# A change to a kernel

A Trainium2 kernel in Tile. Each change is traced through the code before it is run; then its result is given, and at the end why.

## The inputs

From the reference program:

~~~python
D_MODEL = 1024
BATCH = 1
SEQ = 1024
DEPTH = 1
DEC_BATCH = 8
DEC_SEQ = 16
PAST_LEN = 1024
CHUNK = 64
Q_BLOCK = 128
HG_HEADS = 4
HG_DK = 128
HG_DV = 128
MLA_HEADS = 4
MLA_NOPE = 128
MLA_ROPE = 64
MLA_V = 128
Q_LORA = 384
KV_LORA = 256
ROPE_THETA = 10000.0
MLA_SCALE = (MLA_NOPE + MLA_ROPE) ** -0.5
MIX_WIDTH = HG_HEADS * HG_DV + MLA_HEADS * MLA_V
IN_WIDTH = 2 * HG_HEADS * HG_DK + 2 * HG_HEADS * HG_DV + Q_LORA + KV_LORA + MLA_ROPE
D_FF = 2816
CONV_W = 3
EPS = 1e-6
kernel_name = 'hymba_hgrn2_mla_convglu_adaln_stream_step'
_drawn_inputs = setup_inputs
def setup_inputs(seed: int = 0) -> dict:
    key = jax.random.key(seed)
    ks = jax.random.split(key, 26)
    D = D_MODEL
    L = DEPTH
    def nrm(k, shape, scale):
        return jax.random.normal(k, shape, jnp.float32) * scale
    return {
        'x_prompt': nrm(ks[0], (BATCH, SEQ, D), 1.0),
        'x_sample': nrm(ks[1], (DEC_BATCH, DEC_SEQ, D), 1.0),
        'c_prompt': nrm(ks[2], (BATCH, D), 1.0),
        'c_sample': nrm(ks[3], (DEC_BATCH, D), 1.0),
        'cache_kv_latent': nrm(ks[4], (L, DEC_BATCH, PAST_LEN, KV_LORA), 1.0),
        'cache_k_rope': nrm(ks[5], (L, DEC_BATCH, PAST_LEN, MLA_ROPE), 1.0),
        'state_hgrn': nrm(ks[6], (L, DEC_BATCH, HG_HEADS, HG_DK, HG_DV), 0.5),
        'state_ffn_conv': nrm(ks[7], (L, DEC_BATCH, CONV_W - 1, D_FF), 1.0),
        'w_ada': nrm(ks[8], (L, D, 6 * D), 0.5 * D ** -0.5),
        'b_ada': nrm(ks[9], (L, 6 * D), 0.01),
        'norm_mix_gain': 1.0 + nrm(ks[10], (L, D), 0.02),
        'w_in': nrm(ks[11], (L, D, IN_WIDTH), D ** -0.5),
        'hg_lb_logits': nrm(ks[12], (L + 1, HG_HEADS * HG_DK), 0.1),
        'hg_norm_gain': 1.0 + nrm(ks[13], (L, HG_DV), 0.02),
        'mla_q_norm_gain': 1.0 + nrm(ks[14], (L, Q_LORA), 0.02),
        'mla_kv_norm_gain': 1.0 + nrm(ks[15], (L, KV_LORA), 0.02),
        'w_uq': nrm(ks[16], (L, Q_LORA, MLA_HEADS * (MLA_NOPE + MLA_ROPE)), Q_LORA ** -0.5),
        'w_uk': nrm(ks[17], (L, KV_LORA, MLA_HEADS, MLA_NOPE), KV_LORA ** -0.5),
        'w_uv': nrm(ks[18], (L, KV_LORA, MLA_HEADS, MLA_V), KV_LORA ** -0.5),
        'w_out': nrm(ks[19], (L, MIX_WIDTH, D), MIX_WIDTH ** -0.5),
        'norm_ffn_gain': 1.0 + nrm(ks[20], (L, D), 0.02),
        'w_up': nrm(ks[21], (L, D, 2 * D_FF), D ** -0.5),
        'conv_w': nrm(ks[22], (L, CONV_W, D_FF), CONV_W ** -0.5),
        'conv_b': nrm(ks[23], (L, D_FF), 0.01),
        'w_down': nrm(ks[24], (L, D_FF, D), D_FF ** -0.5),
        'final_norm_gain': 1.0 + nrm(ks[25], (D,), 0.02),
    }
def setup_inputs(seed=0):
    import zlib
    import numpy as np
    out = dict(_drawn_inputs(seed))
    spreads = {}
    factors = {'cache_kv_latent': 5.074,
     'cache_k_rope': 8.0,
     'norm_mix_gain': 2.996,
     'hg_norm_gain': 8.0,
     'mla_q_norm_gain': 8.0,
     'mla_kv_norm_gain': 3.011,
     'w_uq': 2.827,
     'w_uk': 3.138,
     'norm_ffn_gain': 8.876,
     'conv_b': 37.322,
     'final_norm_gain': 7.757}
    for name, (base, spread) in spreads.items():
        noise = np.random.default_rng([zlib.crc32(name.encode()), seed]).standard_normal(out[name].shape)
        drawn = base * np.exp(spread * noise) if base else spread * noise
        out[name] = __import__('jax').numpy.asarray(drawn.astype(out[name].dtype))
    for name, factor in factors.items():
        out[name] = (out[name] * factor).astype(out[name].dtype)
    return out
~~~

## The kernel

This version passes the check below. Parts that the changes do not touch are left out, as marked.

~~~python
import math
from contextlib import ExitStack
import numpy as np
import concourse.bacc as bacc
import concourse.bass as bass
import concourse.tile as tile
from concourse import mybir
from concourse.bass_utils import run_bass_kernel_spmd
F32 = mybir.dt.float32
F32R = mybir.dt.float32r
U8 = mybir.dt.uint8
AF = mybir.ActivationFunctionType
ALU = mybir.AluOpType
AX = mybir.AxisListType
P = 128
DM = 1024
SEQ = 1024
NB = 8
DS = 16
NSMP = NB * DS
T = SEQ + NSMP
PAST = 1024
HH = 4
QL = 384
KVL = 256
ROPE = 64
DFF = 2816
NFF = DFF // P
# ... lines 29 to 31 left out
KT = DM // P
TG = 384
NTG = 3
NT = T // P
EXT = 2 + SEQ + NB * (DS + 2)
# ... lines 37 to 48 left out
V_GFIN = 64
V_QG = 72
V_KVG = 75
# ... lines 52 to 72 left out
def _rope_tables():
# ... lines 74 to 77 left out
    cos = np.cos(ang.astype(np.float64)).astype(np.float32)
    sin = np.sin(ang.astype(np.float64)).astype(np.float32)
    return np.tile(cos, (4, 1)), np.concatenate([-sin, sin, -sin, sin], 0)
def layout(i):
# ... lines 82 to 90 left out
    wa = g["w_ada"][0].reshape(KT, P, 6, KT, P)
# ... lines 92 to 95 left out
    def unit(a):
        return a.reshape(a.shape[0] // P, P, a.shape[1]).transpose(1, 0, 2)
    def cols(a, o, n=P):
        return unit(a[:, o:o + n])
    kp = w[:, 2688:2752]
# ... lines 101 to 114 left out
    lat = g["cache_kv_latent"][0]
# ... lines 116 to 142 left out
OUTS = {
# ... lines 144 to 150 left out
def unlayout(o):
    y = o["y"].reshape(DM, T).T
    lat = o["lat_o"].reshape(KVL, T).T
    kpe = o["kpe_o"].T
    cv = o["cv_o"].transpose(2, 3, 1, 0).reshape(9, 2, DFF)
# ... lines 156 to 168 left out
class Layer:
    def __init__(self, tc, I, O, ctx):
        self.tc, self.nc, self.I, self.O = tc, tc.nc, I, O
# ... lines 172 to 174 left out
        self.up = e(tc.tile_pool(name="up", bufs=1))
        self.pp = e(tc.tile_pool(name="pp", bufs=1, space=bass.MemoryType.PSUM))
        self.dp = e(tc.tile_pool(name="dp", bufs=1, space=bass.MemoryType.DRAM))
        self.n = 0
        self.lab = "k"
        self.bg, self.slow = [], []
    def name(self, s):
        self.n += 1
        import sys
# ... lines 184 to 190 stand in the diff
        return self.up.tile([P, n], F32, tag="t", bufs=12, name=self.name(k))
    def ps(self, tag="mm"):
        return self.pp.tile([P, 512], F32, tag=tag, bufs=4, name=self.name(tag))
# ... lines 194 to 209 stand in the diff
        nc.sync.dma_start(raw, src)
        nc.scalar.copy(hi, raw)
        (eng or nc.gpsimd).tensor_sub(lo, raw, hi.bitcast(F32))
        return hi, lo
    def w(self, shape, dt=F32):
        return self.wp.tile(list(shape), dt, tag="w", bufs=7, name=self.name("w"))
    def split(self, hi, lo, raw):
        self.nc.scalar.copy(hi, raw)
        self.nc.vector.tensor_sub(lo, raw, hi.bitcast(F32))
    def mm3(self, out, w, x, start, stop):
        mm = self.nc.tensor.matmul
        mm(out, lhsT=w[0], rhs=x[0], start=start, stop=False)
        mm(out, lhsT=w[0], rhs=x[1], start=False, stop=False)
        mm(out, lhsT=w[1], rhs=x[0], start=False, stop=stop)
    def rstd(self, r, v, l):
        nc = self.nc
        nc.scalar.activation(l, v, AF.Ln)
        nc.scalar.activation(r, l, AF.Exp, scale=-0.5)
        nc.vector.tensor_mul(l, r, r)
        nc.vector.scalar_tensor_tensor(l, v, -0.5, l, op0=ALU.mult, op1=ALU.mult)
        nc.vector.scalar_tensor_tensor(r, l, 1.5, r, op0=ALU.add, op1=ALU.mult)
    def ms(self, v, sq, n, tag="bg"):
        nc = self.nc
        w = sq.shape[-1]
        for o in range(0, w, 512):
            m = min(512, w - o)
            p = self.ps(tag)
            nc.tensor.matmul(p[:, :m], lhsT=self.ones, rhs=sq[:, o:o + m], start=True, stop=True)
            nc.vector.tensor_scalar(v[:, o:o + m], p[:, :m], 1.0 / n, EPS, op0=ALU.mult, op1=ALU.add)
    def explog(self):
        self.tc.keep_in_program_order(self.nc.scalar.preload_act_table_set("natural_log_exp_and_others"))
    def constants(self):
        nc, I = self.nc, self.I
        self.vec = self.const([P, NV])
# ... lines 244 to 260 left out
        V = self.vec
# ... lines 262 to 269 left out
        nc.scalar.activation(ea, ea, AF.Exp)
        nc.scalar.activation(eb, eb, AF.Exp)
        nc.vector.tensor_add(eb, ea, eb)
        nc.vector.reciprocal(eb, eb)
# ... lines 274 to 287 stand in the diff
                nc.tensor.matmul(
                    part[32 * j:32 * j + 32, :256], lhsT=self.sc[:, 4 * half + j], rhs=w[half][:, j],
# ... lines 290 to 296 stand in the diff
        for j, (m, i) in enumerate(ADA_BLOCKS[b]):
            bias = self.vec[:, V_BADA + 8 * m + i:V_BADA + 8 * m + i + 1]
            o = self.mod[:, m, i]
            r = res[:, 9 * j:9 * j + 9]
            if m in (SC1, SC2):
                g = (V_GMIX if m == SC1 else V_GFFN) + i
# ... lines 303 to 312 stand in the diff
        nc = self.nc
        n = min(hi, SEQ)
        if n > lo:
            nc.scalar.activation(t[:, lo:n], t[:, lo:n], AF.Identity, bias=self.mod[:, sh, kt, 0:1], scale=self.mod[:, sc, kt, 0:1])
        if hi > SEQ:
            v = t[:, SEQ:T].rearrange("p (b t) -> p b t", t=DS)
            nc.vector.tensor_mul(v, v, self.smod(sc, kt))
            nc.vector.tensor_add(v, v, self.smod(sh, kt))
    def front(self):
# ... lines 322 to 335 stand in the diff
        ws = [self.wload(I["w_in"][j], [P, KT, P], nc.vector) for j in range(2)]
        stats(0)
        wa = [self.ada_load(0)]
        load(1)
        wa.append(self.ada_load(1))
        load(2)
        h = [(self.u(dt=F32R, s="hh"), self.u(dt=F32R, s="hl")) for _ in range(KT)]
        banks = [self.ps("mm") for _ in range(4)] + [self.ps("bg") for _ in range(2)]
        def prep(kt, g):
            x = xs[kt]
            nc.gpsimd.tensor_mul(x[:, cs[g]], x[:, cs[g]], r[:, cs[g]])
            self.modulate(x, kt, SC1, SH1, TG * g, TG * g + TG)
            self.split(h[kt][0][:, cs[g]], h[kt][1][:, cs[g]], x[:, cs[g]])
# ... lines 349 to 362 stand in the diff
                stats(kt + 1)
            for g in (1, 2):
                if 0 <= kt - g < KT:
                    prep(kt - g, g)
                    mult(kt - g, g)
        self.h = h
        outs = []
        for i in range(2):
            o = self.u(s="po")
            for g in range(NTG):
                nc.scalar.copy(o[:, TG * g:TG * g + TG], banks[3 * i + g][:, :TG])
            outs.append(o)
        return outs
    def unit(self, j, scale=None, steps=3):
        nc = self.nc
        w = self.wload(self.I["w_in"][j], [P, KT, P])
        o = self.u(s="po")
        for g in range(NTG):
            c = slice(TG * g, TG * g + TG)
            p = self.ps()
            for kt in range(KT):
                hi, lo = self.h[kt]
                self.mm3(p[:, :TG], (w[0][:, kt], w[1][:, kt]), (hi[:, c], lo[:, c]), kt == 0, kt == KT - 1)
            if scale is None:
                nc.scalar.copy(o[:, c], p[:, :TG])
            else:
                nc.scalar.mul(o[:, c], p[:, :TG], scale)
            self.step(steps)
        return o
    def vpair(self, pr, steps=3):
# ... lines 393 to 395 left out
        for j in range(NT):
            p = self.ps()
            for kt in range(KT):
                hi, lo = self.h[kt]
                c = slice(P * j, P * j + P)
                w = ws[kt // 4]
                self.mm3(p[:, :256], (hi[:, c], lo[:, c]), (w[0][:, kt % 4], w[1][:, kt % 4]), kt == 0, kt == KT - 1)
            for i in range(2):
                nc.scalar.copy(vs[i][:, j], p[:, P * i:P * i + P])
            if j % 3 == 2:
                self.step(steps)
# ... lines 407 to 436 stand in the diff
                    nc.gpsimd.tensor_copy(vw(X, 0), vw(k, 0))
                    nc.vector.tensor_mul(vw(X, 1), vw(hq, 1), vw(f, 1))
                else:
                    nc.scalar.activation(vw(X, 0), vw(Sa, 0), AF.Exp)
                    nc.scalar.activation(vw(X, 1), vw(Pa, 1), AF.Exp)
                    nc.gpsimd.tensor_mul(vw(X, 0), vw(X, 0), vw(k, 0))
                    nc.vector.tensor_mul(vw(X, 1), vw(X, 1), vw(hq, 1))
# ... lines 444 to 450 left out
            pb = self.ps("bg")
# ... lines 452 to 466 left out
            if h == 0:
                nc.vector.tensor_mul(A, pv, mb)
            else:
                nc.vector.copy_predicated(A[:, :nt], mb, pv)
# ... lines 471 to 477 stand in the diff
        nc.scalar.activation(X[:, :, 1], half(Pa, 1), AF.Exp)
        nc.vector.tensor_mul(X[:, :, 0], X[:, :, 0], half(k, 0))
        nc.vector.tensor_mul(X[:, :, 1], X[:, :, 1], half(hq, 1))
        tf = half(Pa, 0)[:, :, 63:64].to_broadcast([P, 8, 64])
        ts = half(Pa, 1)[:, :, 63:64].to_broadcast([P, 8, 64])
        nc.vector.tensor_add(half(Sa, 0), half(Sa, 0), ts)
        nc.vector.tensor_add(half(Pa, 1), half(Pa, 1), tf)
        nc.scalar.activation(Pa, Pa, AF.Exp)
        nc.scalar.activation(Sa, Sa, AF.Exp)
        yield
        pb = self.ps("bg")
        for j in range(8):
            nc.tensor.matmul(pb[:64, 64 * j:64 * j + 64], lhsT=X[:, j, 0], rhs=X[:, j, 1], start=True, stop=True)
        nc.scalar.copy(AF_[:64, :8, 64:], pb[:64].rearrange("p (j t) -> p j t", t=64))
# ... lines 492 to 498 stand in the diff
            for j in range(m):
# ... lines 500 to 506 stand in the diff
                nc.tensor.matmul(pb[:, P * (j - o):P * (j - o) + P], lhsT=kn[:, j], rhs=v[:, j], start=True, stop=True)
            for j in range(o, o + 4):
                u = pb[:, P * (j - o):P * (j - o) + P]
                if j == 0:
                    nc.vector.tensor_copy(S[:, 0], u)
                else:
# ... lines 513 to 521 stand in the diff
            pb = self.ps("bg")
            nc.tensor.matmul(pb, lhsT=kn[:, 8], rhs=vb[:, o:o + 4], start=True, stop=True)
# ... lines 524 to 530 stand in the diff
            for j in range(o, o + m):
                c = slice(P * (j - o), P * (j - o) + P)
                nc.tensor.matmul(pb[:, c], lhsT=v[:, j], rhs=AF_[:, j], start=True, stop=j == 0)
                if 0 < j < 8:
                    nc.tensor.matmul(pb[:, c], lhsT=S[:, j - 1], rhs=hq[:, P * j:P * j + P], start=False, stop=True)
                elif j == 8:
                    for b in range(NB):
                        nc.tensor.matmul(
                            pb[:, P * (j - o) + DS * b:P * (j - o) + DS * b + DS], lhsT=s0[:, b],
                            rhs=hq[:, SEQ + DS * b:SEQ + DS * b + DS], start=False, stop=b == NB - 1,
                        )
# ... lines 542 to 548 stand in the diff
        nc.gpsimd.tensor_mul(gate, gate, ot)
        nc.vector.tensor_mul(ot, gate, r)
        nc.scalar.dma_start(self.mix[hd], ot)
        yield
    def phase_b(self):
        self.mix = [self.dp.tile([P, T], F32, name=self.name("mix")) for _ in range(8)]
        first = self.front()
        vs = [None] * HH
        for hd in range(HH):
            if hd == 0:
                hf, hg = first
            else:
                hf, hg = self.unit(3 * hd), self.unit(3 * hd + 1)
            hq = self.unit(3 * hd + 2, HSCALE)
            if hd % 2 == 0:
                vs[hd], vs[hd + 1] = self.vpair(hd // 2)
            self.drain()
# ... lines 566 to 619 stand in the diff
                self.split(hi, lo, raw)
                for i, j in enumerate(pr):
                    wq[j] = (hi[:, i], lo[:, i])
            w = wq[u]
            if u < 4:
                hi, lo = self.u([P, SEQ], F32R, s="qh"), self.u([P, SEQ], F32R, s="ql")
                self.q[u] = (hi, lo)
            else:
                raw = self.u(s="qr")
            for g in range(NTG):
# ... lines 630 to 667 stand in the diff
        for h in (2 * pr, 2 * pr + 1):
            hi, lo = self.u([P, SEQ], F32R, s="Kh"), self.u([P, SEQ], F32R, s="Kl")
            for o in (0, 512):
                p = self.ps()
                for c in range(2):
                    w = [a[:, c, P * h:P * h + P] for a in self.wuk]
                    self.mm3(p, w, [a[:, o:o + 512] for a in self.lats[c]], c == 0, c == 1)
                nc.scalar.copy(hi[:, o:o + 512], p)
                nc.vector.tensor_sub(lo[:, o:o + 512], p, hi[:, o:o + 512].bitcast(F32))
            K.append((hi, lo))
        V = []
# ... lines 679 to 693 left out
        for p, _ in pieces:
# ... lines 695 to 711 left out
    def scores(self, h, pj, K):
        nc, mm = self.nc, self.nc.tensor.matmul
        qh, ql = self.q[h]
        qs = self.qs[h]
        r0 = 64 * (h % 2)
        Ps = []
        for i in (2 * pj, 2 * pj + 1):
# ... lines 719 to 722 left out
            pt = self.w([P, SEQ])
# ... lines 724 to 738 left out
    def values(self, h, pj, Ps, V):
        nc = self.nc
        po = self.ps("bg")
        nk = 2 * pj + 2
        Ts = []
        for k in range(0, nk, 2):
            pb = self.ps("bg")
            last = k == nk - 2
            w = 384 if last else 512
            nc.tensor.transpose(pb[:, 0:128], Ps[0][:, P * k:P * k + P], self.ident)
            nc.tensor.transpose(pb[:, 128:256], Ps[1][:, P * k:P * k + P], self.ident)
# ... lines 750 to 756 stand in the diff
        for k in range(nk):
            vv = [a[:, k % 4, P * (h % 2):P * (h % 2) + P] for a in V[k // 4]]
            t = Ts[k // 2]
            if k == nk - 1:
                self.mm3(po[:, 128:256], vv, (t[:, 0, 256:384], t[:, 1, 256:384]), False, True)
            else:
                c = slice(256 * (k % 2), 256 * (k % 2) + 256)
                self.mm3(po[:, :256], vv, (t[:, 0, c], t[:, 1, c]), k == 0, False)
        o = self.s([P, 256])
        nc.scalar.copy(o, po[:, :256])
# ... lines 767 to 775 stand in the diff
                mm(p[:, P * h:P * h + P], lhsT=wk[:, h, P * c:P * c + P], rhs=self.qn_s[:, h], start=True, stop=True)
            for h in range(HH):
                nc.scalar.copy(ql[:, c, :, h], p[:, P * h:P * h + P].rearrange("p (b t) -> p b t", t=DS))
        ln = self.s([P, KVL])
        p = self.ps("bg")
# ... lines 781 to 787 stand in the diff
            lT, ln_ = [], []
            kp = self.u([P, PAST], s="kp")
            nc.sync.dma_start(kp, I["kpeT"][pr])
            for b in bs:
                a = [self.u([P, PAST], s="lT") for _ in range(2)]
                for c in range(2):
                    nc.sync.dma_start(a[c], I["latT"][b, :, c])
                lT.append(a)
            for b in bs:
                a = [self.u([P, 4, KVL], s="ln") for _ in range(2)]
# ... lines 798 to 804 stand in the diff
                    r = slice(64 * j, 64 * j + 64)
                    if o < PAST:
                        sl = slice(o, o + w)
                        k = [lT[j][c][:, sl] for c in range(2)] + [kp[r, sl]]
                    else:
                        sl = slice(DS * b, DS * b + DS)
                        k = [self.lat_s[:, c, sl] for c in range(2)] + [self.kp_s[r, sl]]
# ... lines 812 to 814 left out
            new = self.s([P, DS])
            pb = self.ps("bg")
# ... lines 817 to 820 left out
                ps.append(self.ps("bg"))
# ... lines 822 to 843 left out
                pb = self.ps("bg")
# ... lines 845 to 848 left out
            po = self.ps("bg")
            for k in range(NT):
                for j in range(2):
                    rhs = ln if k == 8 else ln_[j][k // 4][:, k % 4]
                    mm(po[64 * j:64 * j + 64, :KVL], lhsT=PT[:, k, 64 * j:64 * j + 64], rhs=rhs, start=k == 0, stop=k == NT - 1, tile_position=(0, 64 * j))
            ol = self.s([P, KVL])
            nc.scalar.copy(ol, po[:, :KVL])
            yield
            pb = self.ps("bg")
            for c in range(2):
                nc.tensor.transpose(pb[:, P * c:P * c + P], ol[:, P * c:P * c + P], self.ident)
            for j, b in enumerate(bs):
                for c in range(2):
                    nc.scalar.copy(olT[:, c, :, DS * b:DS * b + DS], pb[:, P * c + 64 * j:P * c + 64 * j + 64].rearrange("p (h t) -> p h t", t=DS))
            yield
        wv = self.u([P, 2, 512], s="wv")
        nc.sync.dma_start(wv, I["w_uv"])
        pb = self.ps("bg")
        for h in range(HH):
            for c in range(2):
                mm(pb[:, P * h:P * h + P], lhsT=wv[:, c, P * h:P * h + P], rhs=olT[:, c, h], start=c == 0, stop=c == 1)
        os_ = self.u([P, HH, P], s="os")
        nc.scalar.copy(os_, pb.rearrange("p (h t) -> p h t", t=P))
        for h in range(HH):
# ... lines 873 to 881 stand in the diff
            if pr == 1:
                self.bg.append(self.sample_mla())
            for i in range(2):
                h = 2 * pr + i
                for pj in range(4):
                    Ps = self.scores(h, pj, K[i])
# ... lines 888 to 892 left out
    def mixed(self, g):
        nc = self.nc
        ms = []
        for k in range(0, KT, 3):
            n = min(3, KT - k)
            raw, hi, lo = self.u([P, 3, TG], s="mr"), self.u([P, 3, TG], F32R, s="mh"), self.u([P, 3, TG], F32R, s="ml")
# ... lines 899 to 903 left out
    def proj_out(self, g, ms):
        nc = self.nc
        c = slice(TG * g, TG * g + TG)
        acc = self.s([P, TG])
        for d in range(KT):
            w = self.wload(self.I["w_out"][d], [P, KT, P])
            p = self.ps()
            for k in range(KT):
                self.mm3(p[:, :TG], (w[0][:, k], w[1][:, k]), ms[k], k == 0, k == KT - 1)
            self.residual(self.x2[d], p, d, g, G1)
# ... lines 914 to 927 stand in the diff
        r, v = self.s([P, TG]), self.s([P, TG])
        self.ms(v, acc, DM)
        self.rstd(r, v, acc)
        for d in range(KT):
            t = self.u([P, T], s="t")
            nc.vector.tensor_mul(t[:, c], self.x2[d][:, c], r)
            self.modulate(t, d, SC2, SH2, TG * g, TG * g + TG)
# ... lines 935 to 941 stand in the diff
        self.drain()
        ms = self.mixed(2)
        self.h2 = [(self.u(dt=F32R, s="h2h"), self.u(dt=F32R, s="h2l")) for _ in range(KT)]
        for g in range(2):
            self.norm2(g, accs[g])
        self.norm2(2, self.proj_out(2, ms))
    def residual(self, x2, p, d, g, m):
        nc = self.nc
        lo = TG * g
        hi = min(lo + TG, SEQ)
        nc.vector.scalar_tensor_tensor(x2[:, lo:hi], p[:, :hi - lo], self.mod[:, m, d, 0:1], x2[:, lo:hi], op0=ALU.mult, op1=ALU.add)
        if hi - lo < TG:
            t = self.s([P, P])
            nc.vector.tensor_mul(t.rearrange("p (b t) -> p b t", t=DS), p[:, hi - lo:TG].rearrange("p (b t) -> p b t", t=DS), self.smod(m, d))
            nc.vector.tensor_add(x2[:, SEQ:], x2[:, SEQ:], t)
    def ffn(self):
        nc, I, V = self.nc, self.I, self.vec
        sin, sout = self.s([P, NFF, NB, 2]), self.s([P, NFF, 9, 2])
        nc.sync.dma_start(sin, I["st_c"])
        GR = 2
        for q in range(0, NFF, GR):
            gs = []
# ... lines 964 to 970 stand in the diff
                for g in gg:
                    p = self.ps()
                    self.gemm(p, wa[j], g)
                    lo, hi = TG * g, min(TG * g + TG, SEQ)
                    nc.scalar.copy(ext[j][:, 2 + lo:2 + hi], p[:, :hi - lo])
                    if hi - lo < TG:
                        nc.scalar.copy(self.seqs(ext[j], 2)[:, :, 2:], p[:, hi - lo:TG].rearrange("p (b t) -> p b t", t=DS))
            def conv(j):
# ... lines 979 to 985 stand in the diff
                    nc.vector.scalar_tensor_tensor(c[:, :CV], e[:, i:i + CV], w[i], c[:, :CV], op0=ALU.mult, op1=ALU.add)
                nc.scalar.activation(c[:, :CV], c[:, :CV], AF.Gelu)
            def up_v(j, gg):
                if j not in wv:
                    wv[j] = self.wload(I["w_up"][j, 1], [P, KT, P])
                for g in gg:
# ... lines 992 to 998 stand in the diff
                    lo, hi = TG * g, min(TG * g + TG, SEQ)
                    nc.vector.tensor_mul(t[:, lo:hi], c[:, lo:hi], p[:, :hi - lo])
                    if hi - lo < TG:
                        nc.vector.tensor_mul(
                            t[:, SEQ:].rearrange("p (b t) -> p b t", t=DS),
                            self.seqs(c, 2)[:, :, :DS], p[:, hi - lo:TG].rearrange("p (b t) -> p b t", t=DS))
                gh, gl = self.u(dt=F32R, s="gh"), self.u(dt=F32R, s="gl")
                self.split(gh, gl, t)
# ... lines 1007 to 1027 left out
            order = [(d, g) for g in range(NTG) for d in range(KT)] if end else [(d, g) for d in range(KT) for g in range(NTG)]
            for d, g in order:
                c = slice(TG * g, TG * g + TG)
                p = self.ps("bg")
# ... lines 1032 to 1034 left out
                if end:
                    if d == 0:
                        acc = self.s([P, TG])
# ... lines 1038 to 1043 left out
    def gemm(self, p, w, g):
        c = slice(TG * g, TG * g + TG)
        for k in range(KT):
            self.mm3(p[:, :TG], (w[0][:, k], w[1][:, k]), [a[:, c] for a in self.h2[k]], k == 0, k == KT - 1)
    def final(self, g, acc):
        nc = self.nc
        c = slice(TG * g, TG * g + TG)
        v, r = self.s([P, TG]), self.s([P, TG])
        self.ms(v, acc, DM, "mm")
# ... lines 1053 to 1059 stand in the diff
        L = Layer(tc, I, O, ctx)
        L.constants()
        L.phase_b()
        L.phase_c()
        L.phase_d()
        L.ffn()
def kernel(**inputs):
    arrays = layout(inputs)
    nc = bacc.Bacc("TRN2", target_bir_lowering=False, num_devices=1)
    I = {k: nc.dram_tensor(f"in_{k}", a.shape, mybir.dt.from_np(a.dtype), kind="ExternalInput").ap() for k, a in arrays.items()}
    O = {k: nc.dram_tensor(f"out_{k}", list(s), F32, kind="ExternalOutput").ap() for k, s in OUTS.items()}
# ... lines 1071 to 1074 left out
~~~

## The check

Each version is built for the chip and then run in the instruction-level simulator with its race detector on. The run must end, and the outputs must be finite and agree with the reference within bounds. A version can fail by a data race, a semaphore race, a deadlock, NaN or inf, wrong values, a read of memory that it has not written, or a refusal by the build. The simulator fills memory that was never written with NaN and refuses most reads of bytes that still belong to an earlier tile. Tile gives a tile its slot at its first write; tiles of one tag take their slots in the order in which the code first writes them, while other ready work may be reordered; a deadlock over slots is found when the kernel is built.

## Change 1, to the kernel above

~~~diff
--- before.py
+++ after.py
@@ -184,7 +184,9 @@
         f = sys._getframe(2).f_code.co_name
         return f"{f}_{s}{self.n}"
     def u(self, shape=(P, T), dt=F32, s="u"):
-        return self.up.tile(list(shape), dt, tag="u", bufs=36, name=self.name(s))
+        return self.up.tile(list(shape), dt, tag="u", bufs=24, name=self.name(s))
+    def b(self, shape=(P, T), dt=F32, s="b"):
+        return self.up.tile(list(shape), dt, tag="b", bufs=12, name=self.name(s))
     def s(self, shape, dt=F32):
         return self.up.tile(list(shape), dt, tag="s", bufs=5, name=self.name("s"))
     def t(self, n=1, k="t"):
@@ -194,16 +196,17 @@
     def const(self, shape, dt=F32):
         return self.cp.tile(list(shape), dt, name=self.name("c"))
     def step(self, n):
-        for q, m in ((self.bg, n), (self.slow, 1)):
-            while m > 0 and q:
-                try:
-                    next(q[0])
-                    m -= 1
-                except StopIteration:
-                    q.pop(0)
-    def drain(self):
-        while self.bg:
-            self.step(1000)
+        for _ in range(n):
+            self.advance(self.bg)
+        for _ in range(2):
+            self.advance(self.slow)
+    def advance(self, gens):
+        for g in list(gens):
+            if next(g, self) is self:
+                gens.remove(g)
+    def drain(self, gens=None):
+        while gens or (gens is None and self.bg):
+            self.advance(gens or self.bg)
     def wload(self, src, shape, eng=None):
         nc = self.nc
         raw, hi, lo = self.w(shape), self.w(shape, F32R), self.w(shape, F32R)
@@ -274,14 +277,13 @@
         self.lb, self.omlb = self.const([P, 4]), self.const([P, 4])
         nc.vector.tensor_mul(self.lb, ea, eb)
         nc.vector.tensor_scalar(self.omlb, self.lb, -1.0, 1.0, op0=ALU.mult, op1=ALU.add)
-    def ada_load(self, b):
-        w = [self.u([P, 4, 256], s="wa") for _ in range(2)]
+    def ada_load(self, b, new=None):
+        w = [(new or self.u)([P, 4, 256], s="wa") for _ in range(2)]
         for i in range(2):
             self.nc.sync.dma_start(w[i], self.I["w_ada"][b, :, 4 * i:4 * i + 4])
         return w
-    def ada(self, b, w=None):
-        nc = self.nc
-        w = w or self.ada_load(b)
+    def ada(self, b, w):
+        nc = self.nc
         part = self.ps("bg")
         for half in range(2):
             for j in range(4):
@@ -290,7 +292,8 @@
                     start=half == 0, stop=half == 1, tile_position=(0, 32 * j),
                 )
         sb = self.s([P, 256])
-        nc.vector.tensor_copy(sb, part[:, :256])
+        nc.scalar.copy(sb, part[:, :256])
+        yield
         res = self.ps("bg")
         for j in range(2):
             nc.tensor.matmul(res[:, 9 * j:9 * j + 9], lhsT=sb[:, P * j:P * j + P], rhs=self.sel, start=True, stop=True)
@@ -303,10 +306,12 @@
                 nc.vector.tensor_scalar(o, r, bias, self.vec[:, g:g + 1], op0=ALU.add, op1=ALU.mult)
             else:
                 nc.vector.tensor_scalar_add(o, r, bias)
+        yield
     def ada_rest(self):
         for b in range(8, 24):
-            self.ada(b)
+            w = self.ada_load(b, self.b)
             yield
+            yield from self.ada(b, w)
     def smod(self, m, i):
         return self.mod[:, m, i, 1:9].unsqueeze(2).to_broadcast([P, NB, DS])
     def modulate(self, t, kt, sc, sh, lo, hi):
@@ -322,14 +327,14 @@
         nc, I = self.nc, self.I
         self.lab = "fr"
         cs = [slice(TG * g, TG * g + TG) for g in range(NTG)]
-        xs = [self.u(s="x") for _ in range(KT)]
-        acc, v, r = self.u(), self.u(), self.u()
+        xs = [self.b(s="x") for _ in range(KT)]
+        acc, v, r = self.b(), self.b(), self.b()
         def load(g):
             for kt in range(KT):
                 nc.sync.dma_start(xs[kt][:, cs[g]], I["x"][kt, :, cs[g]])
         def stats(g):
             for kt in range(KT):
-                self.sumsq(acc[:, cs[g]], xs[kt][:, cs[g]], kt == 0)
+                self.sumsq(acc[:, cs[g]], xs[kt][:, cs[g]], kt == 0, nc.vector)
             self.ms(v[:, cs[g]], acc[:, cs[g]], DM, "mm")
             self.rstd(r[:, cs[g]], v[:, cs[g]], acc[:, cs[g]])
         load(0)
@@ -349,14 +354,16 @@
         def mult(kt, g):
             for i in range(2):
                 self.mm3(banks[3 * i + g][:, :TG], (ws[i][0][:, kt], ws[i][1][:, kt]), (h[kt][0][:, cs[g]], h[kt][1][:, cs[g]]), kt == 0, kt == KT - 1)
-        self.ada(0, wa[0])
+        for _ in self.ada(0, wa[0]):
+            pass
         for kt in range(KT + 2):
             if kt < KT:
                 prep(kt, 0)
             if kt + 2 < KT:
                 wa.append(self.ada_load(kt + 2))
             if kt + 1 < KT:
-                self.ada(kt + 1, wa[kt + 1])
+                for _ in self.ada(kt + 1, wa[kt + 1]):
+                    pass
             if kt < KT:
                 mult(kt, 0)
             if kt < 2:
@@ -407,30 +414,30 @@
         return vs
     def hgrn(self, hd, hf, hg, hq, v):
         nc, I = self.nc, self.I
-        s0 = self.u([P, NB, P], s="s0")
+        s0 = self.b([P, NB, P], s="s0")
         nc.sync.dma_start(s0, I["st_h"][hd])
-        f, gate = self.u(s="f"), self.u(s="gate")
+        f, gate = self.b(s="f"), self.b(s="gate")
         nc.scalar.activation(f, hf, AF.Sigmoid)
         nc.scalar.activation(gate, hg, AF.Sigmoid)
         self.explog()
         nc.vector.tensor_scalar(f, f, self.omlb[:, hd:hd + 1], self.lb[:, hd:hd + 1], op0=ALU.mult, op1=ALU.add)
-        k = self.u(s="k")
+        k = self.b(s="k")
         nc.vector.tensor_scalar(k, f, -1.0, 1.0, op0=ALU.mult, op1=ALU.add)
         yield
-        Pa, Sa = self.u(s="Pa"), self.u(s="Sa")
+        Pa, Sa = self.b(s="Pa"), self.b(s="Sa")
         nc.scalar.activation(Pa, f, AF.Ln)
         nc.gpsimd.memset(Sa, 0.0)
         nc.vector.scalar_tensor_tensor(gate, hg, self.vec[:, V_HGG:V_HGG + 1], gate, op0=ALU.mult, op1=ALU.mult)
         yield
         A = self.s([P, NT, 32])
-        AF_ = self.u([P, NT, P], s="AF")
+        AF_ = self.b([P, NT, P], s="AF")
         nc.gpsimd.memset(AF_, 0.0)
         for li, h in enumerate(LEVELS + (32,)):
             ns = T if h <= 8 else SEQ
             if h == 0:
                 xl, xr = k, hq
             else:
-                X = self.u(s="X")
+                X = self.b(s="X")
                 def vw(a, i):
                     return a[:, :ns].rearrange("p (n two h) -> p n two h", two=2, h=h)[:, :, i]
                 if h == 1:
@@ -471,7 +478,7 @@
             yield
         for c in range(0, P, 32):
             nc.vector.tensor_copy(AF_[c:c + 32, :, c:c + 32], A[c:c + 32])
-        X = self.u([P, 8, 2, 64], s="X")
+        X = self.b([P, 8, 2, 64], s="X")
         def half(a, i):
             return a[:, :SEQ].rearrange("p (j c t) -> p j c t", c=2, t=64)[:, :, i]
         nc.scalar.activation(X[:, :, 0], half(Sa, 0), AF.Exp)
@@ -492,7 +499,7 @@
         yield
         nc.gpsimd.tensor_mul(Sa, Sa, k)
         nc.vector.tensor_mul(hq, hq, Pa)
-        kn = self.u([P, NT, P], s="kn")
+        kn = self.b([P, NT, P], s="kn")
         for o in range(0, NT, 4):
             m = min(4, NT - o)
             pb = self.ps("bg")
@@ -500,7 +507,7 @@
                 nc.tensor.transpose(pb[:, P * j:P * j + P], Sa[:, P * (o + j):P * (o + j) + P], self.ident)
             nc.scalar.copy(kn[:, o:o + m], pb[:, :P * m].rearrange("p (j t) -> p j t", t=P))
         yield
-        S = self.u([P, 8, P], s="S")
+        S = self.b([P, 8, P], s="S")
         for o in range(0, 8, 4):
             pb = self.ps("bg")
             for j in range(o, o + 4):
@@ -513,9 +520,9 @@
                     nc.vector.scalar_tensor_tensor(S[:, j], S[:, j - 1], Pa[:, P * j + P - 1:P * j + P], u, op0=ALU.mult, op1=ALU.add)
             yield
         nc.scalar.dma_start(self.O["sp_o"][hd], S[:, 7])
-        vb = self.u([P, NB, P], s="vb")
+        vb = self.b([P, NB, P], s="vb")
         nc.gpsimd.tensor_mul(vb, v[:, 8:9].to_broadcast([P, NB, P]), self.bmask.unsqueeze(2).to_broadcast([P, NB, P]))
-        sn = self.u([P, NB, P], s="sn")
+        sn = self.b([P, NB, P], s="sn")
         dec = Pa[:, SEQ:].rearrange("p (b t) -> p b t", t=DS)[:, :, DS - 1:DS].to_broadcast([P, NB, P])
         nc.gpsimd.tensor_mul(sn, s0, dec)
         for o in range(0, NB, 4):
@@ -524,7 +531,7 @@
             nc.vector.tensor_add(sn[:, o:o + 4], sn[:, o:o + 4], pb.rearrange("p (b t) -> p b t", t=P))
         nc.scalar.dma_start(self.O["ss_o"][hd], sn)
         yield
-        ot, sq = self.u(s="ot"), self.u(s="sq")
+        ot, sq = self.b(s="ot"), self.b(s="sq")
         for o in range(0, NT, 4):
             m = min(4, NT - o)
             pb = self.ps("bg")
@@ -542,7 +549,7 @@
             nc.scalar.copy(ot[:, P * o:P * (o + m)], pb[:, :P * m])
             nc.scalar.activation(sq[:, P * o:P * (o + m)], pb[:, :P * m], AF.Square)
             yield
-        vv, r = self.u(s="vv"), self.u(s="r")
+        vv, r = self.b(s="vv"), self.b(s="r")
         self.ms(vv, sq, P)
         yield
         self.rstd(r, vv, sq)
@@ -566,54 +573,96 @@
             self.bg.append(self.hgrn(hd, hf, hg, hq, vs[hd]))
             if hd == 0:
                 self.slow.append(self.ada_rest())
+    def normed(self, tiles, g, n):
+        nc, V = self.nc, self.vec
+        acc, sq = self.b(s="acc"), self.b(s="sq")
+        nc.scalar.activation(acc, tiles[0], AF.Square)
+        for t in tiles[1:]:
+            nc.scalar.activation(sq, t, AF.Square)
+            nc.vector.tensor_add(acc, acc, sq)
+        yield
+        v, r = self.b(s="v"), sq
+        self.ms(v, acc, n)
+        yield
+        self.rstd(r, v, acc)
+        yield
+        for i, t in enumerate(tiles):
+            nc.vector.scalar_tensor_tensor(t, t, V[:, g + i:g + i + 1], r, op0=ALU.mult, op1=ALU.mult)
+    def rope(self, t):
+        nc = self.nc
+        q = self.b(s="rq")
+        for i in range(4):
+            d, e = 32 * i, 32 * (i ^ 1)
+            nc.sync.dma_start(q[d:d + 32], t[e:e + 32])
+        yield
+        nc.gpsimd.tensor_mul(t, t, self.cos)
+        nc.vector.tensor_mul(q, q, self.sin)
+        nc.vector.tensor_add(t, t, q)
+        yield
+    def latent_q(self, cq):
+        yield from self.normed(cq, V_QG, QL)
+        for t in cq:
+            hi, lo = self.b(dt=F32R, s="cqh"), self.b(dt=F32R, s="cql")
+            self.split(hi, lo, t)
+            self.cqs.append((hi, lo))
+            yield
+    def latent_kv(self, lat):
+        nc = self.nc
+        yield from self.normed(lat, V_KVG, KVL)
+        for j, t in enumerate(lat):
+            nc.scalar.dma_start(self.O["lat_o"][j], t)
+            hi, lo = self.b([P, SEQ], F32R, s="lh"), self.b([P, SEQ], F32R, s="ll")
+            self.split(hi, lo, t[:, :SEQ])
+            nc.gpsimd.tensor_copy(self.lat_s[:, j], t[:, SEQ:])
+            self.lats.append((hi, lo))
+            yield
+    def rope_k(self, kp):
+        nc = self.nc
+        yield from self.rope(kp)
+        nc.scalar.dma_start(self.O["kpe_o"], kp[:ROPE])
+        self.kph, self.kpl = self.b([P, SEQ], F32R, s="kh"), self.b([P, SEQ], F32R, s="kl")
+        self.split(self.kph, self.kpl, kp[:, :SEQ])
+        nc.gpsimd.tensor_copy(self.kp_s, kp[:, SEQ:])
+        yield
+    def rope_q(self, h, rr):
+        nc = self.nc
+        yield from self.rope(rr)
+        a, b = self.u([P, SEQ], F32R, s="qs"), self.u([P, SEQ], F32R, s="qs")
+        nc.scalar.copy(a[:64], rr[:64, :SEQ])
+        nc.vector.tensor_sub(a[64:], rr[:64, :SEQ], a[:64].bitcast(F32))
+        nc.scalar.copy(b[64:], rr[64:, :SEQ])
+        nc.vector.tensor_sub(b[:64], rr[64:, :SEQ], b[64:].bitcast(F32))
+        self.qs[h], self.qs[h + 1] = a, b
+        for j in range(2):
+            src = rr[64 * j:64 * j + 64, SEQ:].rearrange("p (b t) -> p b t", t=DS)
+            for d in range(2):
+                nc.vector.tensor_copy(self.qp_s[64 * d:64 * d + 64, :, h + j], src)
+        yield
     def mla_in(self):
         nc, I, V = self.nc, self.I, self.vec
-        def normed(tiles, g, n):
-            acc, sq = self.u(s="acc"), self.u(s="sq")
-            nc.scalar.activation(acc, tiles[0], AF.Square)
-            for t in tiles[1:]:
-                nc.scalar.activation(sq, t, AF.Square)
-                nc.vector.tensor_add(acc, acc, sq)
-            v, r = self.u(s="v"), sq
-            self.ms(v, acc, n)
-            self.rstd(r, v, acc)
-            for i, t in enumerate(tiles):
-                nc.vector.scalar_tensor_tensor(t, t, V[:, g + i:g + i + 1], r, op0=ALU.mult, op1=ALU.mult)
-        def rope(t):
-            q = self.u(s="rq")
-            for i in range(4):
-                d, e = 32 * i, 32 * (i ^ 1)
-                nc.sync.dma_start(q[d:d + 32], t[e:e + 32])
-            nc.gpsimd.tensor_mul(t, t, cos)
-            nc.vector.tensor_mul(q, q, sin)
-            nc.vector.tensor_add(t, t, q)
-            return t
         cq = [self.unit(12 + j, steps=4) for j in range(3)]
-        cos, sin = self.u(s="cos"), self.u(s="sin")
-        nc.sync.dma_start(cos, I["rope"][0])
-        nc.sync.dma_start(sin, I["rope"][1])
         kp = self.unit(17, steps=4)
-        normed(cq, V_QG, QL)
-        cqs = []
-        for t in cq:
-            hi, lo = self.u(dt=F32R, s="cqh"), self.u(dt=F32R, s="cql")
-            self.split(hi, lo, t)
-            cqs.append((hi, lo))
-        lat = [self.unit(15 + j, steps=6) for j in range(2)]
-        self.smp = self.u([P, 7, P], s="smp")
+        self.drain()
+        self.smp = self.b([P, 7, P], s="smp")
         self.lat_s, self.kp_s, self.qn_s = self.smp[:, :2], self.smp[:, 2], self.smp[:, 3:]
-        kr = rope(kp)
-        nc.scalar.dma_start(self.O["kpe_o"], kr[:ROPE])
-        self.kph, self.kpl = self.u([P, SEQ], F32R, s="kh"), self.u([P, SEQ], F32R, s="kl")
-        self.split(self.kph, self.kpl, kr[:, :SEQ])
-        nc.gpsimd.tensor_copy(self.kp_s, kr[:, SEQ:])
+        self.cqs, self.lats = [], []
+        self.cos, self.sin = self.b(s="cos"), self.b(s="sin")
+        nc.sync.dma_start(self.cos, I["rope"][0])
+        nc.sync.dma_start(self.sin, I["rope"][1])
+        self.bg.append(self.latent_q(cq))
+        lat = [self.unit(15, steps=2)]
         self.drain()
+        self.bg.append(self.rope_k(kp))
+        lat.append(self.unit(16, steps=2))
+        self.drain()
+        self.bg.append(self.latent_kv(lat))
         self.q, self.qs = [None] * HH, [None] * HH
-        self.qp_s = self.u([P, NB, HH, DS], s="qps")
+        self.qp_s = self.b([P, NB, HH, DS], s="qps")
+        order = (4, 0, 1, 5, 2, 3)
         wq = {}
-        for n, u in enumerate((4, 0, 1, 5, 2, 3)):
+        for n, u in enumerate(order):
             if n % 2 == 0:
-                pr = (4, 0, 1, 5, 2, 3)[n:n + 2]
+                pr = order[n:n + 2]
                 raw, hi, lo = self.w([P, 2, 3, P]), self.w([P, 2, 3, P], F32R), self.w([P, 2, 3, P], F32R)
                 for i, j in enumerate(pr):
                     nc.sync.dma_start(raw[:, i], I["w_uq"][:, j])
@@ -630,38 +679,20 @@
                 c = slice(TG * g, TG * g + TG)
                 p = self.ps()
                 for k in range(3):
-                    self.mm3(p[:, :TG], (w[0][:, k], w[1][:, k]), (cqs[k][0][:, c], cqs[k][1][:, c]), k == 0, k == 2)
+                    self.mm3(p[:, :TG], (w[0][:, k], w[1][:, k]), (self.cqs[k][0][:, c], self.cqs[k][1][:, c]), k == 0, k == 2)
                 if u >= 4:
                     nc.scalar.copy(raw[:, c], p[:, :TG])
-                    continue
-                m = min(TG, SEQ - TG * g)
-                c = slice(TG * g, TG * g + m)
-                nc.scalar.copy(hi[:, c], p[:, :m])
-                nc.vector.tensor_sub(lo[:, c], p[:, :m], hi[:, c].bitcast(F32))
-                if m < TG:
-                    nc.scalar.copy(self.qn_s[:, u], p[:, m:TG])
+                else:
+                    m = min(TG, SEQ - TG * g)
+                    c = slice(TG * g, TG * g + m)
+                    nc.scalar.copy(hi[:, c], p[:, :m])
+                    nc.vector.tensor_sub(lo[:, c], p[:, :m], hi[:, c].bitcast(F32))
+                    if m < TG:
+                        nc.scalar.copy(self.qn_s[:, u], p[:, m:TG])
+                self.step(1)
             if u >= 4:
-                h = 2 * (u - 4)
-                rr = rope(raw)
-                a, b = self.u([P, SEQ], F32R, s="qs"), self.u([P, SEQ], F32R, s="qs")
-                nc.scalar.copy(a[:64], rr[:64, :SEQ])
-                nc.vector.tensor_sub(a[64:], rr[:64, :SEQ], a[:64].bitcast(F32))
-                nc.scalar.copy(b[64:], rr[64:, :SEQ])
-                nc.vector.tensor_sub(b[:64], rr[64:, :SEQ], b[64:].bitcast(F32))
-                self.qs[h], self.qs[h + 1] = a, b
-                for j in range(2):
-                    src = rr[64 * j:64 * j + 64, SEQ:].rearrange("p (b t) -> p b t", t=DS)
-                    for d in range(2):
-                        nc.vector.tensor_copy(self.qp_s[64 * d:64 * d + 64, :, h + j], src)
-            if n == 0:
-                normed(lat, V_KVG, KVL)
-                self.lats = []
-                for j, t in enumerate(lat):
-                    nc.scalar.dma_start(self.O["lat_o"][j], t)
-                    hi, lo = self.u([P, SEQ], F32R, s="lh"), self.u([P, SEQ], F32R, s="ll")
-                    self.split(hi, lo, t[:, :SEQ])
-                    nc.gpsimd.tensor_copy(self.lat_s[:, j], t[:, SEQ:])
-                    self.lats.append((hi, lo))
+                self.bg.append(self.rope_q(2 * (u - 4), raw))
+        self.drain()
     def keys(self, pr):
         nc = self.nc
         K = []
@@ -750,7 +781,7 @@
             if not last:
                 nc.tensor.transpose(pb[:, 256:384], Ps[0][:, P * k + P:P * k + 256], self.ident)
             nc.tensor.transpose(pb[:, w - 128:w], Ps[1][:, P * k + P:P * k + 256], self.ident)
-            t = self.u([P, 2, 512], F32R, s="T")
+            t = self.b([P, 2, 512], F32R, s="T")
             nc.scalar.copy(t[:, 0, :w], pb[:, :w])
             nc.vector.tensor_sub(t[:, 1, :w], pb[:, :w], t[:, 0, :w].bitcast(F32))
             Ts.append(t)
@@ -767,9 +798,9 @@
         nc.scalar.dma_start(self.mix[4 + h][:, 256 * pj:256 * pj + 256], o)
     def sample_mla(self):
         nc, I, mm = self.nc, self.I, self.nc.tensor.matmul
-        wk = self.u([P, HH, KVL], s="wkT")
+        wk = self.b([P, HH, KVL], s="wkT")
         nc.sync.dma_start(wk, I["w_ukT"])
-        ql = self.u([P, 2, NB, HH, DS], s="qlat")
+        ql = self.b([P, 2, NB, HH, DS], s="qlat")
         for c in range(2):
             p = self.ps("bg")
             for h in range(HH):
@@ -781,7 +812,7 @@
         for c in range(2):
             nc.tensor.transpose(p[:, P * c:P * c + P], self.lat_s[:, c], self.ident)
         nc.scalar.copy(ln, p[:, :KVL])
-        olT = self.u([P, 2, HH, P], s="olT")
+        olT = self.b([P, 2, HH, P], s="olT")
         yield
         for pr in range(NB // 2):
             bs = (2 * pr, 2 * pr + 1)
@@ -798,7 +829,7 @@
                 for c in range(2):
                     nc.sync.dma_start(a[c], I["lat"][b, :, 4 * c:4 * c + 4])
                 ln_.append(a)
-            pt = self.u([P, T], s="Ps")
+            pt = self.b([P, T], s="Ps")
             nc.gpsimd.memset(pt[:, PAST:], 0.0)
             def score(d, o, w):
                 for j, b in enumerate(bs):
@@ -873,9 +904,14 @@
             nc.scalar.dma_start(self.mix[4 + h][:, SEQ:], os_[:, h])
         yield
     def phase_c(self):
+        nc = self.nc
         self.mla_in()
-        self.wuk = self.wload(self.I["w_uk"], [P, 2, 512])
-        self.wuv = self.wload(self.I["w_uv"], [P, 2, 512])
+        self.wuk, self.wuv = [], []
+        for a, n in ((self.wuk, "w_uk"), (self.wuv, "w_uv")):
+            raw, hi, lo = self.w([P, 2, 512]), self.u([P, 2, 512], F32R), self.u([P, 2, 512], F32R)
+            nc.sync.dma_start(raw, self.I[n])
+            self.split(hi, lo, raw)
+            a += [hi, lo]
         pend = None
         for pr in range(2):
             K, V = self.keys(pr)
@@ -914,14 +950,15 @@
             self.sumsq(acc, self.x2[d][:, c], d == 0)
             self.step(1)
         return acc
-    def sumsq(self, acc, x, first):
-        nc = self.nc
+    def sumsq(self, acc, x, first, eng=None):
+        nc = self.nc
+        eng = eng or nc.gpsimd
         if first:
             nc.scalar.activation(acc, x, AF.Square)
         else:
             sq = self.s([P, TG])
             nc.scalar.activation(sq, x, AF.Square)
-            nc.vector.tensor_add(acc, acc, sq)
+            eng.tensor_add(acc, acc, sq)
     def norm2(self, g, acc):
         nc = self.nc
         c = slice(TG * g, TG * g + TG)
@@ -935,7 +972,7 @@
             self.split(self.h2[d][0][:, c], self.h2[d][1][:, c], t[:, c])
     def phase_d(self):
         nc, I = self.nc, self.I
-        self.x2 = [self.u(s="x2") for _ in range(KT)]
+        self.x2 = [self.b(s="x2") for _ in range(KT)]
         for d in range(KT):
             nc.sync.dma_start(self.x2[d], I["x"][d])
         accs = [self.proj_out(g, self.mixed(g)) for g in range(2)]
@@ -964,7 +1001,7 @@
             ext, cv, wa, wv, gt, pv = {}, {}, {}, {}, {}, {}
             def up_a(j, gg):
                 if j not in ext:
-                    ext[j] = self.u([P, EXT], s="ext")
+                    ext[j] = self.b([P, EXT], s="ext")
                     wa[j] = self.wload(I["w_up"][j, 0], [P, KT, P])
                     nc.gpsimd.memset(ext[j][:, :2], 0.0)
                     nc.gpsimd.tensor_copy(self.seqs(ext[j], 2)[:, :, :2], sin[:, j])
@@ -979,7 +1016,7 @@
                 e = ext[j]
                 nc.gpsimd.tensor_copy(sout[:, j, :8], e[:, SEQ:SEQ + 18 * 8].rearrange("p (n c) -> p n c", c=18)[:, :, :2])
                 nc.gpsimd.tensor_copy(sout[:, j, 8], e[:, EXT - 2:])
-                c = cv[j] = self.u([P, EXT], s="cv")
+                c = cv[j] = self.b([P, EXT], s="cv")
                 w = [V[:, V_CW + NFF * i + j:V_CW + NFF * i + j + 1] for i in range(3)]
                 nc.vector.tensor_scalar(c[:, :CV], e[:, :CV], w[0], V[:, V_CB + j:V_CB + j + 1], op0=ALU.mult, op1=ALU.add)
                 for i in (1, 2):
@@ -992,7 +1029,7 @@
                     pv[j, g] = self.ps()
                     self.gemm(pv[j, g], wv[j], g)
             def gate(j):
-                t = self.u(s="g")
+                t = self.b(s="g")
                 c = cv[j]
                 for g in range(NTG):
                     p = pv[j, g]
@@ -1053,7 +1090,12 @@
         self.rstd(r, v, acc)
         for d in range(KT):
             y = self.u([P, TG], s="y")
-            nc.vector.scalar_tensor_tensor(y, self.x2[d][:, c], self.vec[:, V_GFIN + d:V_GFIN + d + 1], r, op0=ALU.mult, op1=ALU.mult)
+            gain = self.vec[:, V_GFIN + d:V_GFIN + d + 1]
+            if d % 3 == 2:
+                nc.gpsimd.tensor_mul(y, self.x2[d][:, c], r)
+                nc.scalar.mul(y, y, gain)
+            else:
+                nc.vector.scalar_tensor_tensor(y, self.x2[d][:, c], gain, r, op0=ALU.mult, op1=ALU.mult)
             nc.sync.dma_start(self.O["y"][d, :, c], y)
 def body(tc, I, O):
     with ExitStack() as ctx:
~~~

### Trace

1. Hunks in order.
- `u`/`b`: tag "u" drops from 36 to 24 slots; a new tag "b" gets 12.
- `step`/`advance`/`drain`: each step advances every generator in `bg`; `slow` advances twice per `step`; `drain` advances only `bg`.
- `ada_load`/`ada`: allocator argument; `ada` becomes a generator; the PSUM copy moves to ScalarE; tile `sb` (tag "s") now lives across a yield.
- `ada_rest`: three yields per block, `wa` tiles in "b".
- `front`: `xs`, `acc`, `v`, `r` in "b"; the `ada` generators are run out in place.
- `hgrn`: all local tiles in "b".
- `normed`, `rope`, `latent_q`, `latent_kv`, `rope_k`, `rope_q`: generators; tiles in "b", `qs` in "u".
- `mla_in`: reordered with drains.
- `values` `T`; `sample_mla` `wk`, `ql`, `olT`, `pt` in "b".
- `phase_c`: `wuk`/`wuv` hi and lo in "u".
- `sumsq` defaults to GpSimd; `x2`, `ext`, `cv`, `g` in "b"; `final` sends every third `d` through GpSimd and ScalarE.

2. Space. `ext` has `EXT = 2 + 1024 + 8*18 = 1170` columns, 4680 bytes. Before: 36 slots of at least that size. After: 12 of 4680 plus 24 of 4608 as far as the printed "u" tiles go. The total does not grow.

3. Does `ada_rest` finish? It needs 16 blocks x 3 = 48 advances. `unit` calls `step` 3 times, `vpair` 3 times (j = 2, 5, 8), each giving 2 advances. It is appended after hd 0. hd 1: 3 units, 9 calls. hd 2: 9 + 3. hd 3: 9. That is 30 calls, 60 advances, more than 48, so the last block is traced during hd 3's units: 42 advances after hd 2, the other 6 inside `unit(9)`. All of `mod` is written well before `proj_out` reads G1.

4. `front`, tag "b": 8 `xs` + 3 = 11 of 12. Tag "u": 16 `h` + `wa` pairs (at most three pairs, 6) + 2 `outs` = 24 at worst, and the `wa` pairs retire as `ada` runs. It fits.

5. Phase b, tag "u": 16 `h`, plus the running head's `hq`, `v` (and `hf`, `hg` until its second segment), the stored `vs`, and the next head's tiles. During hd 2: `h` 16, `hq1`, `v1`, `hf2`, `hg2`, `hq2`, `v2`, `v3` = 23 if `vs` is in "u" (allocation lines left out). `hf1`, `hg1` are last read in segments traced during `unit(6)`. Under 24.

6. `hgrn`, tag "b". In the level loop: `s0`, `f` (until h == 1), `gate`, `k`, `Pa`, `Sa`, `AF_`, `X` = 8, plus a `wa` pair = 10. Later: `s0`, `gate`, `Pa`, `AF_`, `kn`, `S`, `vb`, `sn` = 8, with `k` and `Sa` finished; 10 with `wa`. At `ot`, `sq`: `s0`, `gate`, `AF_`, `S`, `ot`, `sq`. A `wa` pair is read in the advance after its load. No cycle here.

7. PSUM "bg" (4 slots). `ada` finishes `part` before its first yield and `res` before its second. `sb` in "s" (5 slots) sits beside `A`. Neither tag is exhausted.

8. `mla_in`, "u": 16 `h` + 3 `cq` + `kp` = 20, plus `hq3`, `v3` = 22. After the drain, `lat` adds 2 = 22, and `cq` retires in `latent_q`.

9. `mla_in`, "b", up to `latent_kv`. `smp` takes its slot at first write, which is `rope_k`'s copy into `kp_s`. `latent_q`: `cos`, `sin`, `acc`, `sq`, `v` = 5; `acc` and `v` end in `rstd`, `r` ends at the scaling; 6 `cqs` follow, giving 8. The drain fills `self.cqs` before the q loop reads it. `rope_k`: `rq` (9, then free), `kph`, `kpl`, `smp`: 11 long-lived tiles, namely `cos`, `sin`, 6 `cqs`, `kph`, `kpl`, `smp`.

10. When do these 11 end? `cos`/`sin` are last read in `rope_q(2)`, appended after u = 5 (n = 3). `cqs` are read by matmuls up to n = 5. `kph`/`kpl` have no printed reader in `mla_in`; the `scores` lines are left out. `smp` is read in `sample_mla`. One slot is free.

11. `latent_kv` in the q loop, `step(1)` per group. At n = 0, g = 0 the first advance runs `nc.scalar.activation(acc, tiles[0], AF.Square)`, taking slot 12. Then `nc.scalar.activation(sq, t, AF.Square)` needs a 13th. `acc` is released only after `tensor_add(acc, acc, sq)` and `rstd`, both behind `sq`. So `sq` must wait for a `cos`, `sin` or `cqs` release.

12. Can `cos`/`sin` be released? That needs `rope_q(0)`'s `nc.gpsimd.tensor_mul(t, t, self.cos)` and `nc.vector.tensor_mul(q, q, self.sin)`. `q = self.b(s="rq")` is first written after `sq` and `v` in code order, so it gets no slot before them. `cos` alone: its readers are `tensor_mul(t, t, cos)` on the raw tiles of u = 4 and u = 5, which need only "u" slots and have no dependency on `q`, apart from write-after-read: the DMA into `q` reads `t` before the in-place multiply. That DMA waits for its "b" slot, so `cos` is held too.

13. Can `cqs` be released if the q-loop matmuls run ahead of the stalled `sq`? Their last readers are the matmuls of n = 5 (u = 3). These need "mm" PSUM slots, freed by copies into "u" tiles and into `qn_s` (`smp`, already placed). "u" after `unit(16)`: `h` is free; `lat` 2, `qr` 2, `qh`/`ql` 8 fit in 24. But "u" first writes follow code order: `qr`(n0), `qh0`, `ql0` at n = 1 g = 0. `rope_q(0)` advances at n = 1: g0 the `rq` DMA, g1 the multiplies, g2 the writes of `a`, `b` in tag "u". Those writes read the roped `rr`, which depends on `rq`, stalled by step 12. The tiles of n = 2 (`qh`, `ql` for u = 1) come after `a`, `b` in tag order and cannot be written. Their PSUM tiles never drain; at most four more groups of matmuls run, and n = 4, 5 never do. `cqs` stay held.

14. The cycle: `sq` needs a "b" slot, which needs the n = 5 matmuls, which need the `qh` writes of n = 2, which follow the `qs` writes, which need `rq`, which follows `sq`.

15. Remaining places. `a[64:]` from `rr[:64]` is moved code with both inputs at partition 0. The GpSimd `tensor_add` in `sumsq` and `tensor_mul` in `final` touch SBUF only. `lat_s` is written before `sample_mla` reads it. `ffn`: 8 `x2` + 2 `ext` + 2 `cv` = 12, and `g` needs an `ext` released after `conv`; the ordering lines are left out. Phase c: `kph`, `kpl`, `smp`, `qp_s`, plus `wk`, `ql`, `olT`, `pt` and up to 4 `T` tiles is also tight, but comes later.

16. Weighing. Earlier phases fit their slots. The slot cycle in steps 11 to 14 rests on printed lines, but for the readers of `kph`/`kpl` (step 10), and holds on every schedule, and it is found at build time, before any simulated fault. The forecast is a deadlock over tag "b" in `mla_in`.

Verdict before the run: it deadlocks (chance of passing: 5 in 100).

### Result

The version deadlocked.

~~~text
DeadlockException: Deadlock detected!
Tile normed_sq554_4672 (needed by I-4674, InstActivation from kernel.py::581) is waiting for a slot of tag 'b' of pool 'up' (bufs=12); all of that tag's slots are held by latent_q_cqh530_4514, latent_q_cqh533_4544, latent_q_cqh535_4548, latent_q_cql531_4515, latent_q_cql534_4545, latent_q_cql536_4549, mla_in_cos516_4426, mla_in_sin517_4427, mla_in_smp515_4425, normed_acc553_4671, rope_k_kh544_4620, rope_k_kl545_4621.
Tile mla_in_mm583_4842 (needed by I-4843, InstMatmult from kernel.py::224) is waiting for a slot of tag 'mm' of pool 'pp' (bufs=4); all of that tag's slots are held by mla_in_mm578_4793, mla_in_mm579_4805, mla_in_mm580_4817, mla_in_mm582_4831.
If the tiles on a line above must be live at the same time, raise bufs= for their tag or give some of them another tag.
  line 1113, in kernel: with tile.TileContext(nc) as tc:
~~~

## Trying a fix

Steps 11 to 14 found this cycle. The message's normed_sq554 is the waiting sq of latent_kv on tag 'b' (bufs=12), behind normed_acc553 and six latent_q tiles; mm583 is the stalled matmul output. A repair must take the six cqs off tag "b"; moving only acc, sq and v would leave the lh/ll pairs waiting in the same way.

~~~diff
--- before.py
+++ after.py
@@ -603,5 +603,5 @@
         yield from self.normed(cq, V_QG, QL)
         for t in cq:
-            hi, lo = self.b(dt=F32R, s="cqh"), self.b(dt=F32R, s="cql")
+            hi, lo = self.u(dt=F32R, s="cqh"), self.u(dt=F32R, s="cql")
             self.split(hi, lo, t)
             self.cqs.append((hi, lo))
~~~

Tag "b" then holds cos, sin, kh, kl and smp, plus three temporaries, and later four lh/ll, qps and one rq: 11 of 12. Tag "u" peaks at 24: 16 h, six cqs, the last cq and one lat, once rope_k, which writes only "b", releases kp. The q loop needs at most 22. The remaining risk is that exact fit, and the untested counts of phases c and d, whose allocation lines are partly left out. Chance of passing: 62 in 100.

The patched version deadlocked.

~~~text
DeadlockException: Deadlock detected!
Tile sample_mla_Ps1052_6998 (needed by I-6999, InstMemset from kernel.py::833) is waiting for a slot of tag 'b' of pool 'up' (bufs=12); all of that tag's slots are held by mla_in_qps547_4651, mla_in_smp515_4425, phase_d_x2982_6661, phase_d_x2983_6662, phase_d_x2984_6663, phase_d_x2985_6664, phase_d_x2986_6665, phase_d_x2987_6666, phase_d_x2988_6667, phase_d_x2989_6668, sample_mla_olT805_5907, sample_mla_qlat800_5883.
Tile wload_w1225_7836 (needed by I-7839, InstTensorCopy from kernel.py::214) is waiting for a slot of tag 'w' of pool 'wp' (bufs=7); all of that tag's slots are held by wload_w1208_7724, wload_w1209_7725, wload_w1213_7760, wload_w1214_7761, wload_w1219_7798, wload_w1220_7799, wload_w1224_7835.
If the tiles on a line above must be live at the same time, raise bufs= for their tag or give some of them another tag.
[cut]
~~~

### A second try, on top of the first

The first fault is gone; another that it hid now shows. The message has sample_mla_Ps1052, the pt of a batch pair, waiting for tag 'b' (bufs=12). phase_d traces eight x2 tiles while sample_mla is still unfinished, and proj_out only steps it. Held are eight x2, olT, qlat, smp and qps: 12. pt is the 13th. The x2 tiles live into ffn and final; the other four are read by later parts of sample_mla, behind pt. Moving x2 to "b" set it off. The wload_w1225 line is likely a consequence. A repair must let the last pt be written before x2. Draining first supplies that in code order. Moving pt to "u" would add a tile beside K, V and the cache tiles, and x2 beside the 16 h2 tiles would fill "u". The message is cut.

~~~diff
--- before.py
+++ after.py
@@ -973,4 +973,5 @@
     def phase_d(self):
         nc, I = self.nc, self.I
+        self.drain()
         self.x2 = [self.b(s="x2") for _ in range(KT)]
         for d in range(KT):
~~~

All first writes of sample_mla now precede those of x2, so pt, olT, qlat, smp and qps are released without any x2 slot, and x2 merely waits. The later drain finds nothing. The new order adds no live tile. The remaining risk is ffn, where eight x2, two ext and two cv fill the 12 slots and g must find an ext released; the order of those calls is left out. Values should stay the same. Chance of passing: 72 in 100.

The patched version passed the check.

The run confirms that `cqh`/`cql` in "u" and the drain before `x2` together leave no slot cycle, `ffn` included; the patched version was not run on a chip. "A repair must take the six cqs off tag "b"" is too narrow: freeing enough of the other held "b" slots would also break that cycle. "A repair must let the last pt be written before x2" is false: freeing one of the other held "b" slots would also make room. That the readers of `qlat` and `qps` follow `pt`, and how much room "u" has for `pt`, rests partly on left-out lines. The patch cures both faults and gives up interleaving the rest of `sample_mla` with `proj_out` in code order.

## Why change 1 failed

The rule: a tag has `bufs` slots, tiles of one tag are first written in code order, and a tile holds its slot until its last use. Before the change the tiles now in "b" shared the 36 "u" slots with the other "u" tiles, and neither shortage arose.

The second fault follows the same rule across a phase boundary. A generator left unfinished keeps its tiles while the next phase writes its own in the same tag. Where those new tiles outlive the generator, its remaining first writes may need slots that come free only after it ends. In `phase_d` the `x2` tiles were such tiles: `final` reads them, while `sample_mla` still had a `pt` to write. Finishing the generator in code order puts its last first write ahead of them.

On a chip. The build stops while the instructions are being ordered, so no program exists and nothing reaches a chip.

The trace in hindsight. Step 11 decided it, on the count of step 9, and step 13's stall after a few more matmul groups is borne out by the "mm" line.

Step 1 is false in "all local tiles in "b"" for `hgrn`: `A = self.s([P, NT, 32])` stays in tag "s". Step 9 is wrong to credit the drain with filling `self.cqs`: the six advances inside `unit(15, steps=2)` already append all three pairs, and the drain only ends the generator; the slot count is unaffected.

Step 10's open point on `kh` and `kl` is settled by the message: they are still held. Step 15 listed the tight counts of phase c and `ffn` but missed `phase_d`, where eight `x2` tiles meet an unfinished `sample_mla`. The patched version builds, so phase c and `ffn` have no slot cycle there.

To carry over. When a change splits one pool tag into two smaller ones, count the live tiles of each tag at every first write, including those of a generator still unfinished when the next phase starts. Where the count passes `bufs`, follow each holder's last use and see whether it depends, directly or through waits on other tags, on a tile written later in the same tag.
